# A change to a kernel

A Trainium2 kernel in raw Bass. Each change is traced through the code before it is run; then its result is given, and at the end why.

## The inputs

From the reference program:

~~~python
D_MODEL = 1024
BATCH = 1
SEQ = 512
DEPTH = 2
N_A_LAYERS = DEPTH // 2
N_B_LAYERS = DEPTH - N_A_LAYERS
EXPAND = 2
D_A = EXPAND * D_MODEL
POOL_WINDOWS = (2, 4, 8, 16)
N_POOL_GROUPS = len(POOL_WINDOWS)
POOL_GW = D_A // N_POOL_GROUPS
ATTN_PAIRS = ((128, 1), (512, 4), (2048, 16))
N_GROUPS = len(ATTN_PAIRS)
N_HEADS = 16
HEAD_DIM = D_MODEL // N_HEADS
D_B = N_HEADS * HEAD_DIM
BLK = 128
DN_ALPHA = (2 * DEPTH) ** 0.25
DN_BETA = (8 * DEPTH) ** -0.25
LN_EPS = 1e-5
NEG_INF = -1e30
DEPTH_2 = 1
MIX_W = 1024
CONV_K = 3
CONV_GROUPS = 8
HEAD_DIM_2 = 64
N_KV = 4
HPG = N_HEADS // N_KV
KV_W = N_KV * HEAD_DIM_2
L_CMP = 32
STRIDE_CMP = 16
CMP_HIDDEN = 128
L_SEL = 64
N_SEL_BLOCKS = 16
WINDOW = 512
Q_BLOCK = 16
CHUNK = 128
GM_GROUPS = 8
GM_GW = MIX_W // GM_GROUPS
N_BRANCH = 3
EPS = 1e-6
NEG = -1e30
A_OFF = 0
A_COLS = 4 * MIX_W
B_OFF = A_OFF + A_COLS
B_COLS = 2 * MIX_W + 6 * KV_W + 3 * N_HEADS
C_OFF = B_OFF + B_COLS
C_COLS = 3 * MIX_W
G_OFF = C_OFF + C_COLS
def setup_inputs(seed=0):
    out = dict(first_inputs(seed))
    for name, value in second_inputs(seed + 1).items():
        if name != "x":
            out[name + "_2"] = value
    for name, value in third_inputs(seed + 2).items():
        if name != "x":
            out[name + "_3"] = value
    return out
def setup_inputs(seed=0):
    import zlib
    import numpy as np
    out = dict(_drawn_inputs(seed))
    spreads = {}
    factors = {'norm2_w_3': 3.184}
    for name, (base, spread) in spreads.items():
        noise = np.random.default_rng([zlib.crc32(name.encode()), seed]).standard_normal(out[name].shape)
        drawn = base * np.exp(spread * noise) if base else spread * noise
        out[name] = __import__('jax').numpy.asarray(drawn.astype(out[name].dtype))
    for name, factor in factors.items():
        out[name] = (out[name] * factor).astype(out[name].dtype)
    return out
~~~

## The kernel

This version passes the check below. Parts that the changes do not touch are left out, as marked.

~~~python
import math
import numpy as np
import concourse.bass as bass
from concourse import mybir
from contextlib import ExitStack
F32 = mybir.dt.float32
F32R = mybir.dt.float32r
ACT = mybir.ActivationFunctionType
ALU = mybir.AluOpType
AX = mybir.AxisListType
P = 128
S = 512
D = 1024
KT = D // P
# ... lines 15 to 19 left out
RING = 8
LN_EXP = "natural_log_exp_and_others"
# ... lines 22 to 25 left out
MASKED = 1e33
CTX = 256
CH = 128
LEVELS = 7
EARLY = 6
MOD_FIRST = 8
EARLY_G2 = 6
KEPT = 16
KEPT_FIRST = 20
# ... lines 35 to 46 left out
    at, out = 0, {}
# ... lines 48 to 56 left out
    pre = [(n, i) for n in ("kc", "vc", "ks", "kw") for i in range(2)] + [("v", q) for q in range(4)]
# ... lines 58 to 90 left out
def build(nc, d, out_t):
# ... lines 92 to 94 left out
    with ctx:
# ... lines 96 to 109 left out
        def sem(name):
            phase_sems.append(nc.alloc_semaphore(name=name))
            return phase_sems[-1]
        def lasting(name):
            return ctx.enter_context(nc.semaphore(name))
        arena = sb("arena", ARENA * S)
# ... lines 116 to 122 left out
        ring = sb("ring", RING * 1024)
# ... lines 124 to 127 left out
        vecs = sb("vecs", 512)
        psum = ctx.enter_context(nc.psum_tensor("psum", [P, 8, S], F32))
# ... lines 130 to 136 left out
        def tiles(t0, n):
            return arena[:, t0 * S:(t0 + n) * S].rearrange("p (k n) -> p k n", n=S)
# ... lines 139 to 143 left out
        mean_d = ccol("mean_d", 0, P)
        mean_h = ccol("mean_h", 0, P)
        w_in = [lasting(f"w_in{s}") for s in range(RING)]
        w_used = lasting("w_used")
# ... lines 148 to 150 left out
        NHI = 3
        HB = 78
# ... lines 153 to 158 stand in the diff
                  for s in range(RING)]
        def bank_take(pe, b):
# ... lines 161 to 163 left out
        def stay_busy(pe, b, n):
            bank_take(pe, b)
            for i in range(n):
                last = nc.tensor.matmul(psum[:, b], mean_d, con[:, 0:S], start=True, stop=True)
            last.then_inc(bk_free[b], 1)
        def to_split(t0, n):
            for t in range(t0, t0 + n):
# ... lines 171 to 180 stand in the diff
                                 ).then_inc(w_in[t % RING], 16)
                else:
                    row = t - 8 * KT - 2 * KEPT_TAIL if hd > KT else t
                    sp.dma_start(ring[:, t % RING * 1024:(t % RING + 1) * 1024],
                                 weights[row]).then_inc(w_in[t % RING], 16)
        def hi_part(t):
            return as_r(HB + 2 * (split_no[t] % NHI), 2)
        def lo_part(t):
            return ring_r[t % RING][:, 0:1024]
        def keep_high(act, t, j, hi, hi_in, kept):
            act.wait_ge(w_in[t % RING], 16 * (t // RING + 1))
# ... lines 192 to 195 left out
        def keep_low(pool, t, j, hi, hi_in, lo_in):
            pool.wait_ge(hi_in, j + 1)
            nc.gpsimd.tensor_tensor(lo_part(t), ring[:, t % RING * 1024:(t % RING + 1) * 1024],
                                    hi[j % len(hi)].bitcast(F32), ALU.subtract)
            pool.drain().then_inc(lo_in, 1)
        def keep_store(sp, t, j, hi, lo_in, kept, to):
# ... lines 202 to 207 stand in the diff
                i = split_no[t]
                src = ring[:, t % RING * 1024:(t % RING + 1) * 1024]
                if t in by_act:
                    highs += 1
                    pool.wait_ge(w_hi_in, highs)
# ... lines 213 to 219 stand in the diff
                        nc.gpsimd.tensor_tensor(lo_part(t)[:, 0:256], src[:, 0:256], hi_part(t)[:, 0:256].bitcast(F32),
                                                ALU.subtract)
                        pool.drain().then_inc(first_part, 1)
                        nc.gpsimd.tensor_scalar(hi_part(t)[:, 256:], src[:, 256:], 1.0, 1.0, ALU.mult, ALU.mult)
                        pool.drain()
                        nc.gpsimd.tensor_tensor(lo_part(t)[:, 256:], src[:, 256:], hi_part(t)[:, 256:].bitcast(F32),
                                                ALU.subtract)
                        pool.drain().then_inc(w_split, 1)
                        continue
                    nc.gpsimd.tensor_scalar(hi_part(t), src, 1.0, 1.0, ALU.mult, ALU.mult)
                    pool.drain()
                nc.gpsimd.tensor_tensor(lo_part(t), src, hi_part(t).bitcast(F32), ALU.subtract)
                pool.drain().then_inc(w_split, 1)
# ... lines 233 to 238 left out
        def tile_columns(pe, t, bank, hi, lo, k0=0, n_k=KT, lo_sem=None, kept=None, midway=None):
            pe.wait_ge(w_split, split_no[t] + 1)
# ... lines 241 to 243 left out
            for k in range(KT):
                if lo_sem is not None:
                    pe.wait_ge(lo_sem, k0 + k + 1)
                if kept is not None and k == KT - 1:
# ... lines 248 to 254 stand in the diff
            parts = []
            for t, bank in jobs:
                pe.wait_ge(w_split, split_no[t] + 1)
# ... lines 258 to 267 left out
        m2_row_in, m2_turned, c_in = lasting("m2_row_in"), lasting("m2_turned"), lasting("c_in")
        mod2 = small[:, 16:40].rearrange("p (m i) -> p m i", i=1)
        mod3 = small[:, 88:184].rearrange("p (m i) -> p m i", i=2)
        c2, c3 = (vecs[:, 256 * i:256 * (i + 1)].rearrange("p (k i) -> p k i", i=32) for i in range(2))
# ... lines 272 to 275 left out
        def residual_norm(block, w0, per_out, a_hi, a_lo, a_sem, resid, z, h, h_hi, h_lo, sq0, scale_of,
                          bias_of, name, rows, begun=0, square_next=None):
            st = tiles(sq0 + 2, 2)
            sq = [tiles(t, 1)[:, 0] for t in (50, 51, 52, 53, sq0, sq0 + 1)]
# ... lines 280 to 282 left out
            t_mod = w0 + n_w
            second_bank = 4 if square_next is None else 2
            rest_done, held_in, late_in = sem(name + "rest_done"), sem(name + "held"), sem(name + "late")
            sq_added, sq_total = sem(name + "sq_added"), sem(name + "sq_total")
            centre_in, shift_in, shift_sq_in = sem(name + "centre"), sem(name + "shift"), sem(name + "shift_sq")
# ... lines 288 to 294 stand in the diff
            @block.sync
            def _(sp):
                load_tiles(sp, w0 + RING, n_w + 8)
            @block.gpsimd
            def _(pool):
                halve_tiles(pool, w0, n_w)
                for k in range(1, KT - 1):
# ... lines 302 to 307 stand in the diff
                    bank_take(pe, 4)
                    pe.wait_ge(held_in, 1)
                    nc.tensor.matmul(psum[:, 4], mean_d, st[:, 1], start=True, stop=True).then_inc(centre_in, 1)
                for m in range(KT):
                    midway = held_mean if m == KT - 2 else None
                    if m < begun:
                        if m == 0:
                            pe.wait_ge(w_split, split_no[w0] + 1)
# ... lines 316 to 322 left out
                    else:
                        for part in range(per_out):
                            tile_columns(pe, w0 + m * per_out + part, m % 4, a_hi, a_lo, part * KT,
                                         per_out * KT, a_sem if m == 0 else None,
                                         midway=midway if part == 0 else None)
# ... lines 328 to 331 left out
                nc.tensor.matmul(psum[:, 7], mean_d, z[:, KT - 1], start=False, stop=True).then_inc(shift_in, 1)
                bank_take(pe, 5)
                pe.wait_ge(sq_total, 1)
                nc.tensor.matmul(psum[:, 5], mean_d, sq_sum, start=True, stop=False)
                pe.wait_ge(squared, KT)
# ... lines 337 to 343 stand in the diff
            def _(dve):
# ... lines 345 to 359 left out
                def scale(k):
                    nc.vector.scalar_tensor_tensor(z[:, k], z[:, k], scale_of(k), psum[:, 5], ALU.mult,
                                                   ALU.mult).then_inc(scaled_k, 1)
                def low(k):
                    if h_lo is None:
                        return
                    dve.wait_ge(h_hi_in, k + 1)
                    nc.vector.tensor_tensor(h_lo[k], h[:, k], h_hi[k].bitcast(F32),
                                            ALU.subtract).then_inc(h_lo_in, 1)
# ... lines 369 to 387 left out
                nc.vector.tensor_tensor(st[:, 1], st[:, 1], z[:, KT - 2], ALU.add).then_inc(late_in, 1)
# ... lines 389 to 392 left out
                dve.wait_ge(squared, KT)
# ... lines 394 to 401 left out
                for k in range(KT):
                    if k == KT // 2:
                        dve.drain().then_inc(bk_free[7], 1)
# ... lines 405 to 419 stand in the diff
                    if k >= 6:
                        act.wait_ge(sq_added, k - 5)
                    nc.scalar.activation(sq[k % 6], z[:, k], ACT.Square).then_inc(squared, 1)
                act.wait_ge(shift_in, 1)
                nc.scalar.activation(shift_sq, psum[:, 7], ACT.Square).then_inc(shift_sq_in, 1)
# ... lines 425 to 427 left out
                nc.scalar.activation(psum[:, 5], st[:, 0], ACT.Exp, scale=-0.5).then_inc(rooted_s, 1)
                mod_row(act, t_mod, rows[0], 6, m2_row_in)
                if square_next is None:
                    for k in range(KT):
                        act.wait_ge(scaled_k, k + 1)
                        nc.scalar.activation(h_hi[k], z[:, k], ACT.Identity, bias=bias_of(k))
                        nc.scalar.activation(h[:, k], z[:, k], ACT.Identity, bias=bias_of(k))
                        act.drain().then_inc(h_hi_in, 1)
                    mod_row(act, t_mod + 4, rows[1], second_bank, m2_row_in)
                else:
                    for k in range(KT):
                        act.wait_ge(scaled_k, k + 1)
# ... lines 440 to 448 stand in the diff
            for q in range(4):
                t = t0 + q
                pe.wait_ge(w_in[t % RING], 16 * (t // RING + 1))
                for kk in range(2):
                    k = 2 * q + kk
                    last = strip_product(vec, k, bank, wide(t % RING)[:, kk])
                last.then_inc(w_used, 1)
        def mod_row(act, t0, row, bank, row_in):
            act.wait_ge(w_used, t0 + 4)
            nc.scalar.activation(row, psum[:, bank], ACT.Copy).then_inc(bk_free[bank], 1)
            act.drain().then_inc(row_in, 1)
# ... lines 460 to 484 left out
        def first_block(block):
            x_in = tiles(0, KT)
# ... lines 487 to 506 left out
            C0, W0, V0, Q0 = 32, 40, 64, 88
            O0 = Q0 + 56 + 4 * MOD_FIRST + KEPT_FIRST
# ... lines 509 to 514 stand in the diff
                return Q0 + 7 * p + i + 4 * max(0, p - 1) + (keeps_to(7 * (p - 1) + i) if p else 0)
            def keep_at(j):
                p, i = divmod(keeps[j], 7)
                return q_at(p + 1, i) - 1
# ... lines 519 to 525 stand in the diff
            to_split(O0, 9)
            @block.sync
            def _(sp):
                load_tiles(sp, 0, 1)
                for k in range(KT):
                    sp.dma_start(x_in[:, k], d["x_t"][k * P:(k + 1) * P]).then_inc(x_got[k], 16)
# ... lines 532 to 539 left out
            def _(pe):
# ... lines 541 to 545 left out
                for k in range(KT):
# ... lines 547 to 549 left out
                    elif k == 2:
                        pe.wait_ge(w_split, split_no[0] + 1)
# ... lines 552 to 556 left out
            def _(act):
                for k in range(KT):
                    act.wait_ge(x_got[k], 16)
                    nc.scalar.activation(x_hi[k], x_in[:, k], ACT.Copy).then_inc(x_hi_in, 1)
# ... lines 561 to 582 left out
            def _(dve):
# ... lines 584 to 593 left out
                def low(o):
                    dve.wait_ge(p_hi_in, o + 1)
                    nc.vector.tensor_tensor(p_lo[o], pl[:, o], p_hi[o].bitcast(F32),
                                            ALU.subtract).then_inc(p_lo_in, 1)
                dve.wait_ge(con_got, 16)
                for o in range(16):
                    dve.wait_ge(u_in, o + 1)
                    g = o // 4
                    src = ubuf[o % 2]
                    u = src
                    for level in range(g + 1):
# ... lines 605 to 607 left out
                        src = dst
# ... lines 609 to 628 left out
            def _(pe):
                for j in range(8):
                    t = C0 + j
                    pe.wait_ge(w_split, split_no[t] + 1)
# ... lines 633 to 649 left out
            def _(dve):
                def low(o):
                    dve.wait_ge(g_hi_in, o + 1)
                    nc.vector.tensor_tensor(g_lo[o], sg[:, o], g_hi[o].bitcast(F32),
                                            ALU.subtract).then_inc(g_lo_in, 1)
# ... lines 655 to 667 left out
            h_hi, h_lo = singles(32, 8), singles(40, 8)
            h_sem = residual_norm(block, W0, 2, g_hi, g_lo, g_lo_in, x_in, tiles(24, KT), h, h_hi, h_lo,
# ... lines 670 to 675 left out
            @block.sync
            def _(sp):
# ... lines 678 to 690 stand in the diff
                            k = 2 * q + kk
                            if i == 0:
# ... lines 693 to 712 left out
            def _(act):
                for i in range(6):
                    act.wait_ge(w_used, V0 + 4 * i + 4)
# ... lines 716 to 727 left out
            o_hi, o_lo = singles(11, KT), singles(63, KT)
            z_b = tiles(24, KT)
# ... lines 730 to 752 left out
            o_hi_in, o_lo_in = sem("a_o_hi_in"), sem("a_o_lo_in")
# ... lines 754 to 877 left out
            def _(dve):
# ... lines 879 to 907 left out
                def low(p):
                    dve.wait_ge(o_hi_in, p + 1)
                    nc.vector.tensor_tensor(o_lo[p], gated[:, p], o_hi[p].bitcast(F32),
                                            ALU.subtract).then_inc(o_lo_in, 1)
                def begun(m):
                    dve.wait_ge(w_used, O0 + m + 1)
# ... lines 914 to 935 left out
            def _(act):
# ... lines 937 to 941 left out
                def high(p):
                    act.wait_ge(gate_done, p + 1)
                    nc.scalar.activation(o_hi[p], gated[:, p], ACT.Copy).then_inc(o_hi_in, 1)
# ... lines 945 to 948 left out
                for n in range(NU):
# ... lines 950 to 975 left out
                    if n in mod_steps:
# ... lines 977 to 981 left out
                        mod_row(act, mod_at(g), mod_row_at(g), 1, m3_row_in)
                    if n in high_at:
# ... lines 984 to 1000 stand in the diff
            keep_before = {post[n]: j for j, n in enumerate(keep_at)}
# ... lines 1002 to 1019 left out
            P0 = at[post[0]]
            x = tiles(0, KT)
            h = tiles(16, KT)
            h_hi, h_lo = singles(8, KT), singles(16, KT)
# ... lines 1024 to 1026 left out
            rows2 = [tiles(60 + i, 1)[:, 0] for i in range(2)]
            a_col, g_col = small[:, 40:48], small[:, 48:56]
            hb = small[:, 64:66]
# ... lines 1030 to 1036 stand in the diff
                     for i in range(2)]
            spare = tiles(66, 4)
            w2 = arena[:, 44 * S + 64:44 * S + 64 + P]
# ... lines 1040 to 1049 left out
            cdist = arena[:, 58 * S + 316:58 * S + 440]
            rel = tiles(59, 1)[:, 0]
# ... lines 1052 to 1055 left out
            gl_w_in, w1_in, w2_in, pos_in, rel_in = (sem("h_gl_w_in"), sem("h_w1_in"), sem("h_w2_in"),
                                                     sem("h_pos_in"), sem("h_rel_in"))
            mod_ok = sem("h_mod_ok")
            rooted_s, scaled_k = sem("h_root"), sem("h_scaled")
            h_hi_in, h_lo_in = sem("h_hi_in"), sem("h_lo_in")
# ... lines 1061 to 1064 left out
            ws = arena[:, 36 * S:38 * S].rearrange("p (g i) -> p g i", i=P)
            bank_of = {job: i % 4 for i, job in enumerate(pre[:8])}
            @block.sync
            def _(sp):
# ... lines 1069 to 1084 stand in the diff
            @block.tensor
            def _(pe):
# ... lines 1087 to 1093 stand in the diff
                            mod_turn(pe, g, tiles(46 + g, 1)[:, 0], 1, 4 + g, m2_row_in, m2_turned)
                mod_group(pe, T0, c2, 0)
                stay_busy(pe, 3, 2)
                tiles_together(pe, [(at[job], bank_of[job]) for job in pre[:2]], h_hi, h_lo, h_lo_in)
# ... lines 1098 to 1103 left out
                for q in range(4):
                    w = at["v", q]
                    pe.wait_ge(w_split, split_no[w] + 1)
# ... lines 1107 to 1118 left out
                pe.wait_ge(w1_in, 32)
# ... lines 1120 to 1130 left out
                pe.wait_ge(w2_in, 16)
# ... lines 1132 to 1142 left out
                for k in range(KT):
                    cols_ = slice(48 * k, 48 * (k + 1))
                    last = three(psum[0:48, 3], wgl_hi[:, cols_], wgl_lo[:, cols_], h_hi[k], h_lo[k],
                                 k == 0, k == KT - 1)
# ... lines 1147 to 1161 stand in the diff
                act.wait_ge(gl_w_in, 16)
                nc.scalar.activation(wgl_hi, wgl, ACT.Copy).then_inc(wgl_hi_in, 1)
                for i, job in enumerate(pre[:8]):
# ... lines 1165 to 1190 left out
                for i in range(2):
                    nc.scalar.activation(hid[i], psum[:, i, 0:4 * N_CMP], ACT.Silu,
                                         bias=hb[:, i:i + 1]).then_inc(bk_free[i], 1)
# ... lines 1194 to 1208 left out
            def _(dve):
# ... lines 1210 to 1216 left out
                def low(k):
                    dve.wait_ge(h_hi_in, k + 1)
# ... lines 1219 to 1226 stand in the diff
                        low(k - 2)
                low(KT - 2)
                low(KT - 1)
# ... lines 1230 to 1515 left out
            yc_hi, yc_lo = singles(62, KT), singles(32, KT)
# ... lines 1517 to 1524 stand in the diff
            yg = tiles(24, KT)
# ... lines 1526 to 1559 left out
            def _(pe):
# ... lines 1561 to 1564 left out
                def sum_z(m):
# ... lines 1566 to 1568 left out
                    nc.tensor.matmul(psum[:, 7], mean_d, sqo[:, m % 2], start=(m == 0),
                                     stop=(m == KT - 1)).then_inc(o_sum, 1)
# ... lines 1571 to 1582 stand in the diff
                    if kind in ("g1", "u", "g2"):
                        one(job, h_hi, h_lo)
                    elif kind == "br0":
# ... lines 1586 to 1588 left out
                    elif kind == "gv":
                        q = m % 4
                        pe.wait_ge(w_split, split_no[at[job]] + 1)
# ... lines 1592 to 1626 left out
                for hd in range(N_CT // 2):
# ... lines 1628 to 1635 left out
                    for t in range(2):
                        w = CT0 + 2 * hd + t
                        pe.wait_ge(w_split, split_no[w] + 1)
# ... lines 1639 to 1667 left out
            def _(act):
# ... lines 1669 to 1679 left out
                def take(job):
# ... lines 1681 to 1748 left out
                    else:
# ... lines 1750 to 1760 left out
                        if 2 <= m < 6:
                            for k in (2 * m - 4, 2 * m - 3):
# ... lines 1763 to 1765 left out
                                nc.scalar.activation(ctx_h[:, k], ctx_h[:, k], ACT.Identity, scale=a1c[:, k:k + 1],
                                                     bias=mod3[:, k, 1:2])
# ... lines 1768 to 1781 left out
                for k in range(KT):
# ... lines 1783 to 1785 left out
                    nc.scalar.activation(sqx[:, k % 2], x[:, k], ACT.Square).then_inc(x_sq, 1)
# ... lines 1787 to 1792 left out
                for k in range(KT):
                    act.wait_ge(x_scaled, k + 1)
                    nc.scalar.activation(n_hi[k], hn[:, k], ACT.Identity, scale=a1[:, k:k + 1],
                                         bias=mod3[:, k, 0:1])
                    nc.scalar.activation(hn[:, k], hn[:, k], ACT.Identity, scale=a1[:, k:k + 1],
                                         bias=mod3[:, k, 0:1])
# ... lines 1799 to 1802 left out
            def _(dve):
                def cut_low(lo, src, hi, hi_sem, lo_sem):
# ... lines 1805 to 1838 left out
                for j in range(4):
                    nc.vector.scalar_tensor_tensor(vt[:, j], vt[:, j], stats[:, 48 + 2 * j:49 + 2 * j],
                                                   ln_bc[:, 0:D], ALU.subtract, ALU.mult)
                dve.wait_ge(root_in, 1)
                nc.vector.reciprocal(stats[:, 60:64], stats[:, 56:60])
                dve.drain()
# ... lines 1845 to 1851 stand in the diff
                    nc.vector.tensor_tensor(yg_lo[m], yg[:, m], yg_hi[m].bitcast(F32),
# ... lines 1853 to 1858 stand in the diff
                    dve.drain()
# ... lines 1860 to 1911 left out
        def recurrent_heads(block, hn, n_lo_in, kept_in):
            T0 = w_at[0]
# ... lines 1914 to 1925 left out
            ones = arena[:, 77 * S + 256:77 * S + 512]
# ... lines 1927 to 2549 left out
        def recurrent_tail(block, mod, a2, head_done, out_done, b_in, y_hi_in, sig_b0, outputs, mean_square, squares,
# ... lines 2551 to 2711 left out
            def _(dve):
                def low(k):
                    dve.wait_ge(y_hi_in, k + 1)
                    nc.vector.tensor_tensor(y_lo[k], yg[:, k], y_hi[k].bitcast(F32),
                                            ALU.subtract).then_inc(y_lo_in, 1)
# ... lines 2717 to 2785 left out
                for k in range(KT):
                    nc.vector.tensor_tensor(cv[:, k], cv[:, k], psum[:, 7], ALU.mult).then_inc(scaled_k, 1)
# ... lines 2788 to 2795 left out
            GW, GH = 64, 8
# ... lines 2797 to 2800 left out
            h_hi, h_lo = singles(16, KT), singles(8, KT)
            @block.tensor
            def _(pe):
# ... lines 2804 to 2806 left out
                for m in range(KT):
                    tile_columns(pe, O0 + m, m % 4, m_hi, m_lo, lo_sem=mg_lo_in if m == 0 else None)
# ... lines 2809 to 2812 left out
                nc.tensor.matmul(psum[:, 7], mean_d, sq2[:, (KT - 1) % 2], start=False, stop=True).then_inc(sum_done, 1)
                stay_busy(pe, 1, 6)
            @block.vector
            def _(dve):
                def low(m):
                    dve.wait_ge(mg_hi_in, m + 1)
                    nc.vector.tensor_tensor(m_lo[m], mg[:, m], m_hi[m].bitcast(F32),
                                            ALU.subtract).then_inc(mg_lo_in, 1)
# ... lines 2821 to 2834 left out
                for m in range(KT):
# ... lines 2836 to 2839 left out
                    dve.wait_ge(w_used, O0 + m + 1)
# ... lines 2841 to 2844 left out
                def low2(k):
                    dve.wait_ge(h_hi_in, k + 1)
                    nc.vector.scalar_tensor_tensor(h_lo[k], h2[:, k], mod[:, 24 + k, 0:1], h_hi[k].bitcast(F32),
                                                   ALU.add, ALU.subtract).then_inc(h_lo_in, 1)
# ... lines 2849 to 2857 left out
            def _(act):
                for t in range(B0 - 2 + NHI, B0 + NHI):
                    high_of(act, t)
                for m in range(KT):
# ... lines 2862 to 2874 stand in the diff
                nc.scalar.activation(psum[:, 7], st2[:, 0], ACT.Exp, scale=-0.5).then_inc(root2, 1)
                for k in range(KT):
                    act.wait_ge(scaled2, k + 1)
                    nc.scalar.activation(h_hi[k], h2[:, k], ACT.Identity, bias=mod[:, 24 + k, 0:1]).then_inc(h_hi_in, 1)
            acc2 = [psum[:, 6], psum[:, 7]]
            pre = tiles(72, 2)
# ... lines 2881 to 2896 left out
            def _(act):
                act.wait_ge(grids_zero, 1)
                def gelu(f):
                    act.wait_ge(f_conv, f + 1)
                    nc.scalar.activation(ge[:, f % 2], pre[:, f % 2], ACT.Gelu,
                                         bias=pcol("ffn_b", f)).then_inc(f_gelu, 1)
# ... lines 2903 to 2926 left out
            def _(dve):
                def conv(f):
                    dve.wait_ge(u_in, f + 1)
                    for t in range(9):
                        src = grid[f % 3][:, t // 3:t // 3 + GH, t % 3:t % 3 + GW]
# ... lines 2932 to 2949 left out
                def low(f):
                    dve.wait_ge(gt_hi_in, f + 1)
                    nc.vector.tensor_tensor(t_lo[f], gt[:, f], t_hi[f].bitcast(F32),
                                            ALU.subtract).then_inc(gt_lo_in, 1)
# ... lines 2954 to 2966 left out
            def _(pe):
                for m in range(KT):
                    bank_take(pe, m % 4)
                    for k in range(FT):
# ... lines 2971 to 2974 left out
                        if i % KT == 0:
                            pe.wait_ge(w_split, split_no[t] + 1)
# ... lines 2977 to 2985 left out
                nc.tensor.matmul(psum[:, 7], mean_d, sq3[:, (KT - 1) % 2], start=False, stop=True).then_inc(o_sum, 1)
# ... lines 2987 to 3001 left out
                    dve.drain().then_inc(o_ready, 1)
            @block.scalar
# ... lines 3004 to 3016 stand in the diff
                act.drain()
# ... lines 3018 to 3042 left out
        block = next_block()
        norm_sems = first_block(block)
        block, n_lo_in, kept_in = hybrid_block(block, *norm_sems)
# ... lines 3046 to 3064 left out
def host(inp):
    a = {k: np.asarray(v) for k, v in inp.items()}
    pair = np.stack([blocks(a["w_in_a"][0][:, :2048]), blocks(a["w_in_a"][0][:, 2048:])], axis=1)
    ws = [pair.reshape(-1, P, 1024)]
# ... lines 3069 to 3077 left out
    for pr in range(KT):
        at = P * pr
        own = [blocks(halves_turned(w[:, 1024 * i + at:1024 * i + at + P], i > 0)) for w in (wb, wk) for i in range(3)]
        own += [blocks(wb[:, 3072 + at:3072 + at + P])]
        for i, tile in enumerate(own):
            if pr and 7 * (pr - 1) + i in keeps:
                j = keeps.index(7 * (pr - 1) + i)
                ws += [kept[j:j + 1]]
            ws += [tile]
        if 1 <= pr <= MOD_FIRST - 1:
            ws += [mod[4 * (pr - 1):4 * pr]]
# ... lines 3089 to 3095 stand in the diff
    c0 = b0 + 2 * D + 6 * 256 + 48
    g0 = c0 + 3 * D
    kv = b0 + D
# ... lines 3099 to 3113 left out
    pre, slots, post = hybrid_jobs()
# ... lines 3115 to 3117 left out
    ws = [mod[4 * m:4 * m + 4] if c == "mod" else kind[c][m:m + 1] for c, m in pre + slots + with_kept]
    ws = [ada[16:20]] + ws[:2] + [ada[20:24]] + ws[2:]
    gl = w[:, kv + 1536 + D:c0]
    second = ws
    extra = {
        "w_gl": gl.reshape(KT, P, 48).transpose(1, 0, 2).reshape(P, -1),
        "w_ck1": a["w_ck1_2"][0], "w_cv1": a["w_cv1_2"][0],
        "w_c2": np.concatenate([a["w_ck2_2"][0], a["w_cv2_2"][0]], axis=1),
# ... lines 3126 to 3132 stand in the diff
    par["ln_g"], par["ln_b"] = cols(a["ln_g"]), cols(a["ln_b"])
# ... lines 3134 to 3156 left out
def tables():
# ... lines 3158 to 3178 left out
    rel = np.where(p[:, None] >= c, p[:, None] - c, MASKED)
    t = P * np.arange(4)[None, :, None] + p[:, None, None]
    d = t - 16 * np.arange(N_CMP)[None, None, :] - 31
    cmp_dist = np.where(d >= 0, d, MASKED).reshape(P, -1)
# ... lines 3183 to 3208 left out
~~~

## The check

Each version is built for the chip and then run in the instruction-level simulator with its race detector on. The run must end, and the outputs must be finite and agree with the reference within bounds. A version can fail by a data race, a semaphore race, a deadlock, NaN or inf, wrong values, a read of memory that it has not written, or a refusal by the build. The simulator fills memory that was never written with NaN and refuses most reads of bytes that still belong to an earlier tile.

## Change 1, to the kernel above

~~~diff
--- before.py
+++ after.py
@@ -153,6 +153,7 @@
         bk_free = [lasting(f"bk_free{b}") for b in range(8)]
         bk_uses = [0] * 8
         split_no, split_tiles = {}, {}
+        used_late = {}
         w_hi_in = lasting("w_hi_in")
         first_part = lasting("first_part")
         ring_r = [nc.alloc_sbuf_tensor_at(f"ring_r{s}", [P, 1024], F32R, offset=ring_at + s * 4096)
@@ -171,10 +172,12 @@
                 split_no[t] = splits[0]
                 split_tiles[splits[0]] = t
                 splits[0] += 1
+        def used_at(t):
+            return used_late.get(t, t + 1)
         def load_tiles(sp, t0, n):
             for t in range(t0, min(t0 + n, n_tiles)):
                 if t >= RING:
-                    sp.wait_ge(w_used, t - RING + 1)
+                    sp.wait_ge(w_used, used_at(t - RING))
                 hd, r = divmod(t - heads_at[0], 8) if heads_at else (-1, 0)
                 if 0 <= hd <= KT:
                     sp.dma_start(lo_part(t).bitcast(F32), half_store[4 * hd + r // 2, r % 2]
@@ -202,6 +205,11 @@
             sp.wait_ge(lo_in, j + 1)
             sp.dma_start(half_store[to, 0], hi[j % len(hi)].bitcast(F32)).then_inc(kept, 16)
             sp.dma_start(half_store[to, 1], lo_part(t).bitcast(F32)).then_inc(kept, 16)
+        def high_first(act, t):
+            act.wait_ge(w_in[t % RING], 16 * (t // RING + 1))
+            act.wait_ge(w_used, split_tiles[split_no[t] - NHI] + 1)
+            nc.scalar.activation(hi_part(t), ring[:, t % RING * 1024:(t % RING + 1) * 1024], ACT.Copy)
+            act.drain().then_inc(w_hi_in, 1)
         def halve_tiles(pool, t0, n, by_act=()):
             highs = 0
             for t in range(t0, t0 + n):
@@ -213,7 +221,7 @@
                 else:
                     pool.wait_ge(w_in[t % RING], 16 * (t // RING + 1))
                     if i - NHI in split_tiles:
-                        pool.wait_ge(w_used, split_tiles[i - NHI] + 1)
+                        pool.wait_ge(w_used, used_at(split_tiles[i - NHI]))
                     if t == 0:
                         nc.gpsimd.tensor_scalar(hi_part(t)[:, 0:256], src[:, 0:256], 1.0, 1.0, ALU.mult, ALU.mult)
                         pool.drain()
@@ -248,7 +256,7 @@
                     pe.wait_ge(*kept)
                 last = three(psum[:, bank], w_hi[:, k], w_lo[:, k], hi[k0 + k], lo[k0 + k],
                              k0 + k == 0, k0 + k == n_k - 1)
-                if midway is not None and k == 3:
+                if midway is not None and k == 1:
                     midway()
             last.then_inc(w_used, 1 if kept is None else 2)
         def tiles_together(pe, jobs, hi, lo, lo_sem):
@@ -288,7 +296,8 @@
             power_in, var_in = sem(name + "power"), sem(name + "var")
             centred, squared = sem(name + "centred"), sem(name + "squared")
             rooted_s, scaled_k = sem(name + "rooted"), sem(name + "scaled")
-            h_hi_in, h_lo_in, h_in = sem(name + "h_hi"), sem(name + "h_lo"), sem(name + "h")
+            h_hi_in, h_lo_in = sem(name + "h_hi"), sem(name + "h_lo")
+            h_in, h_late_in = sem(name + "h"), sem(name + "h_late")
             last_shifts = []
             def tiles_used(m):
                 return w0 + (1 + max(0, m + 1 - begun) if begun else (m + 1) * per_out)
@@ -302,6 +311,10 @@
                     pool.wait_ge(squared, k + 1)
                     nc.gpsimd.tensor_tensor(sq_sum, sq[0] if k == 1 else sq_sum, sq[k % 6], ALU.add)
                     pool.drain().then_inc(sq_added if k < KT - 2 else sq_total, 1)
+                if square_next is not None:
+                    for k in range(5):
+                        pool.wait_ge(scaled_k, k + 1)
+                        nc.gpsimd.tensor_scalar(h[:, k], z[:, k], bias_of(k), None, ALU.add).then_inc(h_in, 1)
             @block.tensor
             def _(pe):
                 def held_mean():
@@ -337,7 +350,7 @@
                 nc.tensor.matmul(psum[:, 5], mean_d, sq[(KT - 1) % 6], start=False, stop=True).then_inc(power_in, 1)
                 pe.wait_ge(c_in, 1)
                 mod_group(pe, t_mod, c2, 6)
-                mod_group(pe, t_mod + 4, c2, second_bank)
+                mod_group(pe, t_mod + (5 if square_next is None else 4), c2, second_bank)
                 if square_next is None:
                     stay_busy(pe, 0, 1)
             @block.vector
@@ -405,15 +418,15 @@
                     scale(k)
                     if k + 4 < KT:
                         unshift(k + 4)
-                    if k >= 2:
-                        low(k - 2)
-                low(KT - 2)
+                        low(k)
+                    elif k > 4:
+                        low(k - 1)
                 low(KT - 1)
                 dve.sem_inc(bk_free[5], 1)
             @block.scalar
             def _(act):
                 def shifted(k):
-                    nc.scalar.activation(h[:, k], z[:, k], ACT.Identity, bias=bias_of(k)).then_inc(h_in, 1)
+                    nc.scalar.activation(h[:, k], z[:, k], ACT.Identity, bias=bias_of(k)).then_inc(h_late_in, 1)
                 nc.scalar.preload_act_table_set(LN_EXP)
                 for k in range(KT):
                     act.wait_ge(centred, k + 1)
@@ -440,9 +453,7 @@
                         square_next(act, k, z[:, k], bias_of(k))
                         if k == 1:
                             mod_row(act, t_mod + 4, rows[1], second_bank, m2_row_in)
-                        if k >= 2 and k < KT - 1:
-                            shifted(k - 2)
-                    last_shifts.append((h_in, shifted))
+                    last_shifts.append((h_in, h_late_in, shifted))
             return h_lo_in if square_next is None else last_shifts[0]
         def mod_group(pe, t0, vec, bank):
             bank_take(pe, bank)
@@ -509,6 +520,8 @@
             keeps = first_keeps()
             keep_hi = [as_r(74, 2)]
             keep_hi_in, keep_lo_in, kept_in = sem("f_keep_hi"), sem("f_keep_lo"), sem("f_kept")
+            def v_tile(i):
+                return V0 + i if i else V0 - 4
             def keeps_to(f):
                 return sum(k <= f for k in keeps)
             def q_at(p, i):
@@ -519,7 +532,9 @@
             def mod_at(g):
                 return Q0 + 14 + 11 * g + keeps_to(7 * g + 6) if g < KT - 1 else O0 - 4
             to_split(0, 56)
-            to_split(V0, 24)
+            to_split(v_tile(0), 1)
+            to_split(v_tile(1), 23)
+            used_late[v_tile(0)] = V0 + 1
             for p in range(KT):
                 for i in range(7):
                     to_split(q_at(p, i), 1)
@@ -678,13 +693,14 @@
                 load_tiles(sp, V0 + RING, 24)
             @block.gpsimd
             def _(pool):
-                halve_tiles(pool, V0, 24)
+                halve_tiles(pool, v_tile(0), 1)
+                halve_tiles(pool, v_tile(1), 23)
             @block.tensor
             def _(pe):
                 for i in range(6):
                     g = i % 3
                     for q in range(4):
-                        t = V0 + 4 * i + q
+                        t = v_tile(4 * i + q)
                         pe.wait_ge(w_split, split_no[t] + 1)
                         w_hi, w_lo = parts_of(t, S)
                         for kk in range(2):
@@ -984,17 +1000,17 @@
                         high(high_at[n])
                 high(PAIRS - 1)
             pre_squared, pre_summed = sem("h_sq"), sem("h_sum")
-            pre_sq = tiles(62, 2)
+            pre_sq = tiles(64, 4)
             def pre_square(act, k, src, bias):
-                if k >= 2:
-                    act.wait_ge(pre_summed, k - 1)
-                nc.scalar.activation(pre_sq[:, k % 2], src, ACT.Square, bias=bias).then_inc(pre_squared, 1)
-            x_in_place, shifted = residual_norm(block, O0 + EARLY, 1, o_hi, o_lo, o_lo_in, h, z_b, h, None, None, 56,
+                if k >= 4:
+                    act.wait_ge(pre_summed, k - 3)
+                nc.scalar.activation(pre_sq[:, k % 4], src, ACT.Square, bias=bias).then_inc(pre_squared, 1)
+            x_in, x_late_in, shifted = residual_norm(block, O0 + EARLY, 1, o_hi, o_lo, o_lo_in, h, z_b, h, None, None, 56,
                           lambda k: pcol("ln_g", 8 + k), lambda k: pcol("ln_b", 8 + k), "l2_",
                           [tiles(i, 1)[:, 0] for i in (48, 49)], EARLY, pre_square)
             w_at[0] = O0 + 17
-            return pre_squared, pre_summed, x_in_place, shifted
-        def hybrid_block(block, squared, summed_k, x_in_place, shifted):
+            return pre_squared, pre_summed, x_in, x_late_in, shifted
+        def hybrid_block(block, squared, summed_k, x_in, x_late_in, shifted):
             T0 = w_at[0]
             pre, slots, post = hybrid_jobs()
             keep_at = [5 + 27 * j // 8 for j in range(KEPT)]
@@ -1030,7 +1046,7 @@
             nmax = [small[:, 66 + 3 * b:69 + 3 * b] for b in range(3)]
             rsum = [small[:, 75 + 3 * b:78 + 3 * b] for b in range(3)]
             rinv = [small[:, 224 + 3 * b:227 + 3 * b] for b in range(3)]
-            sq, st = tiles(62, 2), tiles(64, 2)
+            sq, st = tiles(64, 4), tiles(68, 2)
             w1 = [arena[:, (24 + 4 * i) * S:(28 + 4 * i) * S].rearrange("p (l m) -> p l m", m=P) for i in range(2)]
             HS = S // 2
             stack = [arena[:, (32 + 5 * i) * S:(32 + 5 * i) * S + 5 * HS].rearrange("p (g n) -> p g n", n=HS)
@@ -1069,16 +1085,19 @@
                 sp.dma_start(tiles(46, 1)[:, 0, 0:KT * 48], d["w_gl"]).then_inc(gl_w_in, 16)
                 for i in range(2):
                     sp.dma_start(stack[i][:, 4], d["pos"][:, i * HS:(i + 1) * HS]).then_inc(pos_in, 16)
-                load_tiles(sp, T0 + RING, P0 - T0)
+                load_tiles(sp, T0 + RING, at[pre[7]] - T0 - RING)
+                sp.wait_ge(squared, KT)
+                sp.wait_ge(x_in, 5)
+                sp.wait_ge(x_late_in, 3)
+                for i, name in enumerate(("w_ck1", "w_cv1")):
+                    sp.dma_start(w1[i], d[name].rearrange("(l d) m -> d l m", d=P)).then_inc(w1_in, 16)
+                sp.dma_start(w2, d["w_c2"]).then_inc(w2_in, 16)
+                sp.dma_start(rel, d["rel"]).then_inc(rel_in, 16)
+                sp.dma_start(cdist, d["cmp_dist"]).then_inc(rel_in, 16)
+                load_tiles(sp, at[pre[7]], P0 + RING - at[pre[7]])
             @block.gpsimd
             def _(pool):
-                halve_tiles(pool, at[pre[0]], 2)
-                pool.wait_ge(x_in_place, KT)
-                for i, name in enumerate(("w_ck1", "w_cv1")):
-                    pool.dma_start(w1[i], d[name].rearrange("(l d) m -> d l m", d=P)).then_inc(w1_in, 16)
-                pool.dma_start(w2, d["w_c2"]).then_inc(w2_in, 16)
-                pool.dma_start(rel, d["rel"]).then_inc(rel_in, 16)
-                pool.dma_start(cdist, d["cmp_dist"]).then_inc(rel_in, 16)
+                halve_tiles(pool, at[pre[0]], 2, [at[job] for job in pre[:2]])
                 for job in (pre + slots)[2:] + post[0:NHI]:
                     if job[0] != "mod":
                         halve_tiles(pool, at[job], 1)
@@ -1087,7 +1106,7 @@
                 bank_take(pe, 4)
                 for k in range(KT):
                     pe.wait_ge(squared, k + 1)
-                    nc.tensor.matmul(psum[:, 4], mean_d, sq[:, k % 2], start=(k == 0),
+                    nc.tensor.matmul(psum[:, 4], mean_d, sq[:, k % 4], start=(k == 0),
                                      stop=(k == KT - 1)).then_inc(summed_k, 1)
                     if k == 3:
                         for g in (2, 3):
@@ -1147,15 +1166,18 @@
                 last.then_inc(gl_done, 1)
             @block.scalar
             def _(act):
+                for job in pre[:2]:
+                    high_first(act, at[job])
                 act.wait_ge(summed_k, KT)
                 nc.scalar.activation(st[:, 0], psum[:, 4], ACT.Ln, bias=ccol("eps"))
                 act.drain()
                 nc.scalar.activation(psum[:, 4], st[:, 0], ACT.Exp, scale=-0.5).then_inc(rooted_s, 1)
-                mod_row(act, T0, rows2[0], 0, m2_row_in)
                 act.wait_ge(mod_ok, 1)
                 for k in range(KT):
                     act.wait_ge(scaled_k, k + 1)
                     nc.scalar.activation(h_hi[k], h[:, k], ACT.Identity, bias=mod2[:, k:k + 1]).then_inc(h_hi_in, 1)
+                    if k == 0:
+                        mod_row(act, T0, rows2[0], 0, m2_row_in)
                     if k < 3:
                         shifted(5 + k)
                 mod_row(act, LAST_G, rows2[1], 5, m2_row_in)
@@ -1219,8 +1241,7 @@
                     nc.vector.scalar_tensor_tensor(h_lo[k], h[:, k], mod2[:, k:k + 1], h_hi[k].bitcast(F32),
                                                    ALU.add, ALU.subtract).then_inc(h_lo_in, 1)
                 for k in range(KT):
-                    if k >= 5:
-                        dve.wait_ge(x_in_place, k + 1)
+                    dve.wait_ge(x_in if k < 5 else x_late_in, k + 1 if k < 5 else k - 4)
                     nc.vector.scalar_tensor_tensor(h[:, k], x[:, k], a_col[:, k:k + 1], psum[:, 4], ALU.mult,
                                                    ALU.mult).then_inc(scaled_k, 1)
                     if k >= 2:
@@ -1517,8 +1538,7 @@
             yn_hi, yn_lo = singles(70, KT), singles(24, KT)
             vt = arena[:, 62 * S:70 * S].rearrange("p (j n) -> p j n", j=4)
             ln_bc = arena[:, 32 * S:36 * S]
-            bs = arena[0:1, 38 * S:40 * S]
-            ones = vecs[0:1, 0:P]
+            bs = arena[:, 38 * S:40 * S]
             stats = vecs[:, P:P + 64]
             keep_hi = [as_r(60, 2)]
             keep_hi_in, keep_lo_in, kept_in = sem("p_keep_hi"), sem("p_keep_lo"), sem("p_kept")
@@ -1571,12 +1591,9 @@
                 def spatial(g):
                     b = 4 + g % 2
                     bank_take(pe, b)
-                    nc.tensor.matmul(psum[:, b].rearrange("p (n i) -> p n i", i=P), ones,
-                                     bs[:, g * P:(g + 1) * P].unsqueeze(1).to_broadcast([1, 4, P]),
-                                     start=True, stop=False, skip_group_check=True)
                     for n in range(4):
                         last = nc.tensor.matmul(psum[:, b, n * P:(n + 1) * P], vt[:, n, g * P:(g + 1) * P],
-                                                ws[:, g], start=False, stop=(n == 3), skip_group_check=True)
+                                                ws[:, g], start=True, stop=True)
                     last.then_inc(sp_done, 1)
                 for job in post[1:]:
                     kind, m = job
@@ -1845,7 +1862,6 @@
                 for j in range(4):
                     nc.vector.scalar_tensor_tensor(vt[:, j], vt[:, j], stats[:, 60 + j:61 + j],
                                                    ln_bc[:, D:2 * D], ALU.mult, ALU.add)
-                nc.vector.memset(ones, 1.0)
                 dve.drain().then_inc(gv_ready, 1)
                 def low_g(m):
                     dve.wait_ge(yg_hi_in, m + 1)
@@ -1853,6 +1869,10 @@
                                             ALU.subtract).then_inc(yg_lo_in, 1)
                 for g in range(8):
                     dve.wait_ge(sp_done, g + 1)
+                    spatial_out = psum[:, 4 + g % 2].rearrange("p (n i) -> p n i", i=P)
+                    nc.vector.tensor_tensor(spatial_out, spatial_out,
+                                            bs[:, g * P:(g + 1) * P].unsqueeze(1).to_broadcast([P, 4, P]), ALU.add)
+                    dve.drain()
                     dve.wait_ge(u_in, g + 1)
                     nc.vector.tensor_tensor(yg[:, g], yg[:, g], psum[:, 4 + g % 2],
                                             ALU.mult).then_inc(bk_free[4 + g % 2], 1)
@@ -2862,13 +2882,13 @@
                     act.wait_ge(mg_raw, m + 1)
                     nc.scalar.activation(m_hi[m], mg[:, m], ACT.Copy).then_inc(mg_hi_in, 1)
                     high_of(act, B0 + m + NHI)
+                nc.scalar.preload_act_table_set(LN_EXP)
                 for m in range(KT):
                     act.wait_ge(x_done, m + 1)
                     if m >= 3:
                         act.wait_ge(sq_added, m - 2)
                     nc.scalar.activation(sq2[:, m % 2] if m else st2[:, 1], x[:, m], ACT.Square).then_inc(sq_done, 1)
                     high_of(act, O0 + m + NHI)
-                nc.scalar.preload_act_table_set(LN_EXP)
                 act.wait_ge(sum_done, 1)
                 nc.scalar.activation(st2[:, 0], psum[:, 7], ACT.Ln, bias=ccol("eps"))
                 act.drain()
@@ -3004,13 +3024,13 @@
             def _(act):
                 for m in range(FT):
                     high_of(act, D0 + m)
+                nc.scalar.preload_act_table_set(LN_EXP)
                 for m in range(KT):
                     act.wait_ge(o_done, m + 1)
                     if m >= 3:
                         act.wait_ge(o_added, m - 2)
                     nc.scalar.activation(sq3[:, m % 2] if m else st3[:, 1], x[:, m], ACT.Square).then_inc(o_sq, 1)
                     nc.scalar.activation(x[:, m], x[:, m], ACT.Copy, scale=pcol("final_w", m))
-                nc.scalar.preload_act_table_set(LN_EXP)
                 act.drain().then_inc(o_sq, 1)
                 act.wait_ge(o_sum, 1)
                 nc.scalar.activation(st3[:, 0], psum[:, 7], ACT.Ln, bias=ccol("eps"))
@@ -3089,7 +3109,7 @@
     ws += [mod[4 * (MOD_FIRST - 1):4 * MOD_FIRST]]
     ada = wide_blocks(a["w_ada_2"][0])
     out_b = blocks(a["w_out_b"][0])
-    ws = ws[:3] + [ada[0:8]] + ws[3:] + [out_b[:EARLY], a["w_out_b"][0][None, 7 * P:], out_b[EARLY:], ada[8:16]]
+    ws = ws[:3] + [ada[0:4], ws[3][:1], ada[4:8], ws[3][1:]] + ws[4:] + [out_b[:EARLY], a["w_out_b"][0][None, 7 * P:], out_b[EARLY:], ada[8:16]]
     first = ws
     w = a["w_in_2"][0]
     b0 = 4 * D
@@ -3126,7 +3146,7 @@
         "pos": np.concatenate([by_pair(a["pos_ck_2"][0]), by_pair(a["pos_cv_2"][0])], axis=1),
         "ln_bc": np.broadcast_to(np.concatenate([a["ln_g_2"][0], a["ln_b_2"][0]]), (P, 2 * D)),
         "w_s": a["w_s_2"][0].transpose(2, 0, 1).reshape(P, -1),
-        "b_s": a["b_s_2"][0].reshape(1, -1),
+        "b_s": np.broadcast_to(a["b_s_2"][0].reshape(1, -1), (P, D)),
     }
     par = {n: np.zeros((P, c), np.float32) for n, c in PARAMS}
     par["scale_a"] = cols(a["scale_a"])
~~~

### Trace

1. Hunks in order.
- `used_late`/`used_at`: per-tile release counts on `w_used`, used by `load_tiles` and `halve_tiles`.
- `high_first`: an ACT write of `hi_part(t)` with an increment of `w_hi_in`.
- `midway` fires at k == 1.
- `h_in` is split into `h_in` (Pool) and `h_late_in` (ACT); Pool writes h[0..4].
- Second `mod_group` starts at `t_mod + 5` in the first norm; the order of `low` changes.
- `v_tile(0) = V0 - 4`, with matching changes to splits, PE reads and host order.
- `pre_sq`/`sq` move to arena tiles 64-67, four deep; `st` moves to 68-69.
- The w1, w2, rel and cdist DMAs move from Pool to sync.
- `halve_tiles(pool, at[pre[0]], 2, [...])` takes ACT-made high parts; `mod_row` T0 moves.
- DVE waits become `x_in`/`x_late_in`.
- `bs` covers 128 partitions; `ones` and the bias matmul go, and a DVE add replaces them.
- The `LN_EXP` preload moves ahead of the squares, twice.

2. V tile order. C0, W0, V0, Q0 = 32, 40, 64, 88 gives `t_mod` = 40 + 16 = 56. The host order is ada 56-59, V at 60, ada 61-64, V at 65-87. `mod_group(t_mod + 5)` reads 61-64, which agrees. PE consumption counts are 60 after the first group, 64 after the second, then 65 after tile 60. `mod_row(act, t_mod + 4, ...)` waits for 64, the end of the second group. `used_late[60]` = 65 is exact. Tiles 61-64 are released at 62-65, each one late and therefore safe.

3. Can load 68 hang? It waits for 65, which needs tile 60; its load waited for 53. PE reaches tile 60 after group 61-64, and tile 64's load waits for `used_at(56)` = 57. No cycle shows in one instruction stream. `first_block` and `hybrid_block` are given the same `block`, so no block end is printed between these parts.

4. High slots for V. Tile 60 has split number 56, tile 65 has 57, tile 67 has 59. For tile 67, `split_tiles[56]` is 60 and `used_at(60)` = 65, the right use. ACT's `V0 + 4 * i + 4` at i = 0 is 68: uses of 60, 65, 66 and 67 bring the count to 68. Closed.

5. `low` order. k = 0..3 calls low(0..3); k = 4 calls none; k = 5, 6, 7 call low(4), low(5), low(6); then `low(KT - 1)`. Each of eight is called once, in order. low(k) waits on `h_hi_in`, which follows the `scale(k)` already issued. No hang.

6. Pool shift. `pool.wait_ge(scaled_k, k + 1)` orders the z read after DVE's scaling. DVE in the hybrid part waits `x_in` k + 1 for k < 5 and `x_late_in` 1..3 for k = 5..7. ACT runs `shifted(5 + k)` after scaled 1..3, from x[0..2], so no cycle. The operand is SBUF, legal for Pool.

7. Squares ring. Square k overwrites slot k % 4 after `pre_summed` >= k - 3, meaning matmul k - 4 completed. PE reads `sq[:, k % 4]` of the same tiles 64-67. These overlap `o_lo` (63-70), whose readers finish before the sums that gate the squares. `spare = tiles(66, 4)` now overlaps `sq` and `st`; its users are left out, so nothing is concluded there.

8. Sync DMAs. at[pre[7]] = T0 + 15, so loads T0+8..T0+14 go first and the second call ends at P0 + RING, as before. T0+14 waits for `w_used` T0 + 7, after both pre tiles. The sync engine then waits `squared` 8, `x_in` 5, `x_late_in` 3. Those cover the readers of z at tiles 24-31 before `w1` lands. No cycle.

9. Spatial bias. Four matmuls with start and stop each write disjoint 128-column parts of one bank. Per the Trainium skill's PSUM page, a first-matmul flag clears bits and not data, and nothing accumulates here, so the values stand. The DVE add has one PSUM and one SBUF input, waits `sp_done`, and is followed by `dve.drain()`. The DMA into `bs` is left out.

10. `high_first` itself. T0+4 and T0+5 follow split tiles O0..O0+8, so the slots' previous owners are O0+6 and O0+7, waited at O0+7 and O0+8. ACT has already passed `w_used` O0+17 in `mod_row`, so it cannot block. It drains, then increments `w_hi_in`: totals 1 and 2. Pool's call starts `highs = 0` and waits 1, then 2. Correct for these two tiles.

11. What do those two increments do to later users of `w_hi_in`? The semaphore is `lasting("w_hi_in")`, not a `sem` that goes into `phase_sems`. `halve_tiles` restarts with `highs = 0` on every call. The later tail runs `high_of(act, B0 + m + NHI)`, `high_of(act, O0 + m + NHI)` and `high_of(act, D0 + m)` on ACT. The body of `high_of` and the later Pool call are left out. Still, the printed `by_act` branch waits only on `w_hi_in`, and the passing code has no other printed setting of high parts by ACT for that branch.

12. With the count starting at 2 in that later call: first ACT tile, `highs` = 1, wait for 1 is met at once; second, wait for 2 is met; third, wait for 3 is met by the first tile's high part. In general Pool may start tile j after ACT finished only tile j - 2. That branch has no `w_in` wait, so the `w_hi_in` wait alone ordered Pool after both the weight DMA and ACT's write.

13. Consequence. Pool runs `tensor_tensor(lo_part(t), src, hi_part(t)...)` while ACT's write of `hi_part(t)` and the DMA into `ring[:, t % RING ...]` may be outstanding. Its output `lo_part(t)` is the same ring bytes, so ACT's read of the source is exposed too. Pool and ACT are separate queues. The Trainium skill's architecture page says engines synchronize only through semaphores. Nothing printed rebases `highs` or clears the count.

14. Preloads and `midway`. Square and Copy after an `LN_EXP` load are cheap functions; the Trainium skill's ScalarE page says cheap functions such as copy stand in every set, without naming Square in that list, though the first norm already squares under `LN_EXP`. `held_mean` at k == 1 uses bank 4, away from the m % 4 banks. Both are quiet.

15. Weighing. The V reorder, the release counts, the square ring and the DMA move close. The fault is the lasting `w_hi_in`, advanced by two while each Pool call counts from zero; a later ACT-split call then reads unordered ring and high bytes. The remaining doubt is the unseen body of `high_of` and any unseen clear. The forecast is a data race between Pool and ACT or the weight DMA in the recurrent tail.

Verdict before the run: it fails with a data race (chance of passing: 17 in 100).

### Result

The version passed the check. It also gave the right result on a Trainium2 chip.

## Why change 1 passed

A near version failed with a data race:

~~~text
RaceCondition: Single-core race (core 0)
WRITE(arena_r_82_2_226) without proper synchronization with prior op READ(arena_r_82_2_226) which is PE instruction #1380, but this WRITE is only synchronized with PE instructions through #1362.
Prior Instruction I-3026 :  PE Matmult out=[dt.float32@psum_set+1536:[[4096, 128], [1, 512]]] in=[dt.float32r@arena_r_82_2_226_set:[[1024, 128], [1, 512]], dt.float32r@arena_r_40_1_90_set+384:[[512, 128], [1, 128]]] start_tensor_calc=False stop_tensor_calc=False tile_size=(128, 128) tile_position=(0, 0) 
[cut]
~~~

From that version to this one:

~~~diff
--- before.py
+++ after.py
@@ -154,5 +154,5 @@
         bk_uses = [0] * 8
         split_no, split_tiles = {}, {}
-        late_slots = {}
+        used_late = {}
         w_hi_in = lasting("w_hi_in")
         first_part = lasting("first_part")
@@ -173,8 +173,10 @@
                 split_tiles[splits[0]] = t
                 splits[0] += 1
+        def used_at(t):
+            return used_late.get(t, t + 1)
         def load_tiles(sp, t0, n):
             for t in range(t0, min(t0 + n, n_tiles)):
                 if t >= RING:
-                    sp.wait_ge(w_used, late_slots.get(t, t - RING + 1))
+                    sp.wait_ge(w_used, used_at(t - RING))
                 hd, r = divmod(t - heads_at[0], 8) if heads_at else (-1, 0)
                 if 0 <= hd <= KT:
@@ -220,5 +222,5 @@
                     pool.wait_ge(w_in[t % RING], 16 * (t // RING + 1))
                     if i - NHI in split_tiles:
-                        pool.wait_ge(w_used, split_tiles[i - NHI] + 1)
+                        pool.wait_ge(w_used, used_at(split_tiles[i - NHI]))
                     if t == 0:
                         nc.gpsimd.tensor_scalar(hi_part(t)[:, 0:256], src[:, 0:256], 1.0, 1.0, ALU.mult, ALU.mult)
@@ -533,5 +535,5 @@
             to_split(v_tile(0), 1)
             to_split(v_tile(1), 23)
-            late_slots[v_tile(0) + RING] = V0 + 1
+            used_late[v_tile(0)] = V0 + 1
             for p in range(KT):
                 for i in range(7):
~~~

The easiest place to break is the high slot of the moved V tile. Tile `V0 - 4` = 60 has split number 56, and `HB + 2 * (split_no[t] % NHI)` gives 82. Tile 67 has split number 59 and takes slot 82 again. PE uses tiles 61-64 before tile 60, so 60 is the 65th use counted in `w_used`. `used_late[v_tile(0)] = V0 + 1` holds 65, and `pool.wait_ge(w_used, used_at(split_tiles[i - NHI]))` makes Pool wait for it.

The near version gave the late count to the ring load only, through `late_slots`. Its Pool wait was `split_tiles[i - NHI] + 1` = 61, met while PE was still on the modulation tiles. The message fits: a write to `arena_r_82_2_226` is ordered with PE through #1362, but PE #1380 reads it. That matmul's moving operand is 512 wide, as in the V product. The printed part names no writing instruction. Both versions make the ring load of tile 68 wait for 65, so the only wait that differs is Pool's before tile 67, and the write behind it that goes to slot 82 is Pool's `tensor_scalar` into `hi_part(67)`.

The rule is in the code: `w_used` counts uses in PE order, so `t + 1` is exact only for tiles used in index order, and too low for a tile used later than its index. Before this change V ran from `V0` upward, in that order.

The trace in hindsight. Steps 12 and 13 went wrong, and so did the forecast that step 15 drew from them. Step 11 quoted the code correctly and admitted that the body of `high_of` and the later Pool call were left out, yet step 12 opened with "With the count starting at 2 in that later call" and step 13 turned that into a race. That a later printed `by_act` wait starts with those two increments unaccounted for was assumed; `highs = 0` and `lasting("w_hi_in")` do not show it. The passing run reports no such race; which unseen line settles it is not printed, so the point should have stayed open.

Step 13's "Nothing printed rebases" was used as proof from absence. Step 15 then ranked the unseen hazard above the places that the printed lines decide.

Steps 2 to 4 hold on recount: uses 60, 64, 65, the tile order, split numbers 56 and 59, and the wait for 65. Step 4 had found the line that the near version lacked, and should have been named as the riskiest access.

To carry over. When a change makes an engine use tiles out of index order while a counting semaphore frees them, check that every wait that recycles a buffer of such a tile, the ring slot and the high slot alike, waits for at least its position in the order of use.
